# A change to a kernel

A Trainium2 kernel in raw Bass. Each change is traced through the code before it is run; then its result is given, and at the end why.

## The inputs

From the reference program:

~~~python
D_MODEL = 2048
BATCH = 1
SEQ = 256
DEPTH = 1
CHUNK = 64
D_PLE = 256
FOX_HEAD_DIM = 64
FOX_WIDTH = D_MODEL // 2
FOX_HEADS = FOX_WIDTH // FOX_HEAD_DIM
Q_BLOCK = 128
SSD_HEAD_DIM = 64
SSD_WIDTH = D_MODEL // 2
SSD_HEADS = SSD_WIDTH // SSD_HEAD_DIM
SSD_GROUPS = 2
SSD_STATE = 128
SSD_CONV = 4
SSD_CONV_DIM = SSD_WIDTH + 2 * SSD_GROUPS * SSD_STATE
MIX_WIDTH = FOX_WIDTH + SSD_WIDTH
IN_SPLITS = [
    FOX_WIDTH,
    FOX_WIDTH,
    FOX_WIDTH,
    FOX_HEADS,
    SSD_WIDTH,
    SSD_GROUPS * SSD_STATE,
    SSD_GROUPS * SSD_STATE,
    SSD_WIDTH,
    SSD_HEADS,
]
IN_COLS = int(sum(IN_SPLITS))
D_FF = 5632
FFN_CONV = 3
EPS = 1e-6
kernel_name = "hybrid_fox_ssd_convffn_ple"
_drawn_inputs = setup_inputs
def setup_inputs(seed: int = 0) -> dict:
    key = jax.random.key(seed)
    ks = jax.random.split(key, 24)
    f32 = jnp.float32
    def nrm(k, shape, scale):
        return jax.random.normal(k, shape, f32) * scale
    def gain(k, shape):
        return 1.0 + 0.05 * jax.random.normal(k, shape, f32)
    dt0 = jnp.exp(jax.random.uniform(ks[8], (DEPTH, SSD_HEADS), f32,
                                     np.log(1e-3).astype(np.float32), np.log(1e-1).astype(np.float32)))
    dt_bias = dt0 + jnp.log(-jnp.expm1(-dt0))
    return {
        "x": jax.random.normal(ks[0], (BATCH, SEQ, D_MODEL), f32),
        "p": jax.random.normal(ks[1], (DEPTH, BATCH, SEQ, D_PLE), f32),
        "mix_norm_w": gain(ks[2], (DEPTH, D_MODEL)),
        "w_in": nrm(ks[3], (DEPTH, D_MODEL, IN_COLS), D_MODEL ** -0.5),
        "fox_forget_bias": jax.random.uniform(ks[4], (DEPTH, FOX_HEADS), f32, 1.0, 4.0),
        "ssd_conv_w": nrm(ks[5], (DEPTH, SSD_CONV, SSD_CONV_DIM), SSD_CONV ** -0.5),
        "ssd_conv_b": nrm(ks[6], (DEPTH, SSD_CONV_DIM), 0.02),
        "ssd_dt_bias": dt_bias,
        "ssd_A_log": jnp.log(jax.random.uniform(ks[7], (DEPTH, SSD_HEADS), f32, 1.0, 16.0)),
        "ssd_D": gain(ks[9], (DEPTH, SSD_HEADS)),
        "ssd_norm_w": gain(ks[10], (DEPTH, SSD_WIDTH)),
        "w_out": nrm(ks[11], (DEPTH, MIX_WIDTH, D_MODEL), MIX_WIDTH ** -0.5),
        "ffn_norm_w": gain(ks[12], (DEPTH, D_MODEL)),
        "w_gate_up": nrm(ks[13], (DEPTH, D_MODEL, 2 * D_FF), D_MODEL ** -0.5),
        "ffn_conv_w": nrm(ks[14], (DEPTH, FFN_CONV, D_FF), FFN_CONV ** -0.5),
        "ffn_conv_b": nrm(ks[15], (DEPTH, D_FF), 0.02),
        "w_down": nrm(ks[16], (DEPTH, D_FF, D_MODEL), D_FF ** -0.5),
        "ple_norm_w": gain(ks[17], (DEPTH, D_MODEL)),
        "w_ple_gate": nrm(ks[18], (DEPTH, D_MODEL, D_MODEL), D_MODEL ** -0.5),
        "w_ple_proj": nrm(ks[19], (DEPTH, D_PLE, D_MODEL), D_PLE ** -0.5),
        "final_norm_w": gain(ks[20], (D_MODEL,)),
    }
def setup_inputs(seed=0):
    import zlib
    import numpy as np
    out = dict(_drawn_inputs(seed))
    spreads = {}
    factors = {'ssd_conv_b': 3.428, 'ffn_conv_b': 6.964, 'ple_norm_w': 8.0}
    for name, (base, spread) in spreads.items():
        noise = np.random.default_rng([zlib.crc32(name.encode()), seed]).standard_normal(out[name].shape)
        drawn = base * np.exp(spread * noise) if base else spread * noise
        out[name] = __import__('jax').numpy.asarray(drawn.astype(out[name].dtype))
    for name, factor in factors.items():
        out[name] = (out[name] * factor).astype(out[name].dtype)
    return out
~~~

## The kernel

This version passes the check below. Parts that the changes do not touch are left out, as marked.

~~~python
from contextlib import ExitStack
import concourse.bass as bass
from concourse import mybir
F32 = mybir.dt.float32
F32R = mybir.dt.float32r
BF16 = mybir.dt.bfloat16
ALU = mybir.AluOpType
ACT = mybir.ActivationFunctionType
AX_X = mybir.AxisListType.X
P = 128
EPS = 1e-6
MASKED = -1e30
RING = 4
CHUNK = 1024
COLS = 512
MT = COLS // P
# ... lines 17 to 20 left out
def build(nc, x, p, mix_norm_w, w_in, fox_forget_bias, ssd_conv_w, ssd_conv_b, ssd_dt_bias, ssd_A_log,
          ssd_D, ssd_norm_w, w_out, ffn_norm_w, w_gate_up, ffn_conv_w, ffn_conv_b, w_down, ple_norm_w,
          w_ple_gate, w_ple_proj, final_norm_w, out):
    _, T, D = x.shape
    TT = T // P
    KD = D // P
# ... lines 27 to 49 left out
    win_v, wout_v, wgu_v, wdn_v, wpg_v, wpp_v = map(rows, (w_in, w_out, w_gate_up, w_down, w_ple_gate, w_ple_proj))
    class Group:
        def __init__(self, name, view, col, operand, banks, chunks, by_token=False, cols=COLS):
# ... lines 53 to 55 left out
    SET_A, SET_B, SET_C, SET_D = (2, 3), (4, 5), (0, 1), (6, 7)
    KP = KD // 2
    in_cols = [("q0", c_q), ("bc", c_b), ("x0", c_x), ("x1", c_x + COLS), ("k0", c_k), ("q1", c_q + COLS),
               ("k1", c_k + COLS), ("v0", c_v), ("v1", c_v + COLS), ("z0", c_z), ("z1", c_z + COLS)]
    in_groups = []
    for n, c in in_cols:
        banks = lambda: (SET_A, SET_B)[len(in_groups) % 2]
        if n == "q0" or n[0] == "v":
            in_groups.append(Group(n, win_v, c, "h", banks(), KP, n[0] == "v"))
        else:
            for i in range(2):
                in_groups.append(Group(n + "ab"[i], win_v, c + i * HALF, "h", banks(), KP // 2, cols=HALF))
    wide_names = [g.name for g in in_groups if g.wide]
    assert in_groups[-1].banks == SET_A
    OUT_SETS, DOWN_SETS = (SET_B, SET_A, SET_C, SET_D), (SET_C, SET_A, SET_B, SET_D)
    out_groups = [Group(f"o{i}", wout_v, COLS * i, "mix", b, KP, by_token=True) for i, b in enumerate(OUT_SETS)]
    halves = [(g, 0, KP // 2) for g in range(3)] + [(g, KP // 2, KP) for g in range(3)] + [(3, 0, KP)]
    front = [(g, c) for g in in_groups for c in range(g.chunks)]
    front += [(out_groups[g], c) for g, a, b in halves for c in range(a, b)]
    n_ffn = len(front)
    n_down = n_ffn + NU * KU
    KDN = FT // 2
    NDN = D // COLS
    n_ple = n_down + NDN * KDN
    PROJ_AT = 6
    GATE_BANKS, PROJ_BANKS = (SET_C, SET_A), SET_B
    tail = []
    for i in range(NDN):
        pg = Group(f"pg{i}", wpg_v, COLS * i, "h", GATE_BANKS[i % 2], KP, by_token=True)
        tail += [(pg, c) for c in range(KP)]
        tail.insert(-(KP - PROJ_AT), (Group(f"pp{i}", wpp_v, COLS * i, "p", PROJ_BANKS, 1, by_token=True), 0))
# ... lines 87 to 92 stand in the diff
    ctx = ExitStack()
    with ctx:
        def sb(name, shape, dt=F32):
            return ctx.enter_context(nc.sbuf_tensor(name, shape, dt))
        def sem(name):
            return ctx.enter_context(nc.semaphore(name))
        xtok = sb("xtok", [P, TT, D])
        h_parts = sb("h_parts", [P, KD, 2, T], F32R)
        hHi, hLo = h_parts[:, :, 0, :], h_parts[:, :, 1, :]
        w_raw = sb("w_raw", [P, RING, CHUNK])
        w_hi, w_lo = sb("w_hi", [P, RING, CHUNK], F32R), sb("w_lo", [P, RING, CHUNK], F32R)
# ... lines 104 to 106 left out
        par_mix = sb("par_mix", [P, KD])
# ... lines 108 to 170 left out
        bias_tok, a_tok = (at(n, [P, 2 * H], offset=70 * K1 + (12 + i) * 8 * H) for i, n in enumerate(("bias_tok", "a_tok")))
        idle_in = at("idle_in", [P, COLS], BF16, offset=72 * K1)
        mixHi, mixLo = at("mixHi", [P, KD, T], F32R, 0), at("mixLo", [P, KD, T], F32R, 16 * K1)
# ... lines 174 to 180 left out
        gate_x = at("gate_x", [P, TT, COLS], offset=16 * K1)
        pg_sig = at("pg_sig", [P, TT, COLS], offset=20 * K1)
        gain_fin = at("gain_fin", [P, D], offset=24 * K1)
        squares = at("squares", [P, COLS], offset=32 * K1)
        out_ssq = at("out_ssq", [P, TT, NDN], offset=34 * K1)
        last_hi, last_lo = (at(n, [P, KP - 1, CHUNK], F32R, offset=36 * K1 + 4 * CHUNK * (KP - 1) * i)
                            for i, n in enumerate(("last_hi", "last_lo")))
        out_sum, out_root, out_rms = (at(n, [P, TT], offset=34 * K1 + 128 * (i + 1))
                                      for i, n in enumerate(("out_sum", "out_root", "out_rms")))
        unread = at("unread", [P, 1], offset=34 * K1 + 512)
        ps = ctx.enter_context(nc.psum_tensor("ps", [P, 8, 512], F32))
        par_ffn, par_ple = (par[:, 0, i * KD:(i + 1) * KD] for i in range(2))
        o = 2 * KD
        par_ssdn, o = par[:, 0, o:o + WT], o + WT
        par_cb, o = par[:, 0, o:o + CT], o + CT
        par_fb = par[:, 0, o:o + FT]
        par_spans = (o + FT, KC * CT + FT, 2 * FT)
        assert max(par_spans) <= P
        par_cw = [par[:, 1, i * CT:(i + 1) * CT] for i in range(KC)]
        par_fw = [par[:, 1, KC * CT:KC * CT + FT], par[:, 2, 0:FT], par[:, 2, FT:2 * FT]]
        w_landed = [sem(f"w_landed{s}") for s in range(RING)]
        w_hi_made, w_lo_made, w_used = sem("w_hi_made"), sem("w_lo_made"), sem("w_used")
        first_landed, first_hi_made, first_lo_made = map(sem, ("first_landed", "first_hi_made", "first_lo_made"))
        gain_landed, gain_turned, gain_copied = sem("gain_landed"), sem("gain_turned"), sem("gain_copied")
        par_landed, p_landed = sem("par_landed"), sem("p_landed")
        tables_loaded, idle_in_made = sem("tables_loaded"), sem("idle_in_made")
        x_landed = [sem(f"x_landed{j}") for j in range(len(X_PIECES))]
        fd_landed, small_landed, alog_landed = sem("fd_landed"), sem("small_landed"), sem("alog_landed")
# ... lines 209 to 215 stand in the diff
        rms_placed = sem("rms_placed")
        dve_evac = sem("dve_evac")
        part_made, part_added, qk_scaled, qk_landed, conv_first = map(
            sem, ("part_made", "part_added", "qk_scaled", "qk_landed", "conv_first"))
        conv_step, silu_made = sem("conv_step"), sem("silu_made")
        xs_turned, xdt_made, xdt_hi_made, xdt_lo_made = map(sem, ("xs_turned", "xdt_made", "xdt_hi_made", "xdt_lo_made"))
        cb_ready, cb_copied = sem("cb_ready"), sem("cb_copied")
        wfd_hi_made, wfd_lo_made, fd_ready, fd_step, fd_abs, fd_exp, a_exp = map(
            sem, ("wfd_hi_made", "wfd_lo_made", "fd_ready", "fd_step", "fd_abs", "fd_exp", "a_exp"))
        fd_copied, fd_turned, falls_made, falls_turned, cum_made, cum_turned = map(
            sem, ("fd_copied", "fd_turned", "falls_made", "falls_turned", "cum_made", "cum_turned"))
        fox_rows_made, dt_copied = sem("fox_rows_made"), sem("dt_copied")
        d_paired = sem("d_paired")
        ssd_rows_made, ssd_rows_out, falls_bounded = sem("ssd_rows_made"), sem("ssd_rows_out"), sem("falls_bounded")
        q_filled, fox_rows_out, fox_rows_landed = sem("q_filled"), sem("fox_rows_out"), sem("fox_rows_landed")
        spread_landed = [sem(f"spread_landed{s}") for s in range(ROWS_AHEAD)]
        v_hi_made, v_lo_made = sem("v_hi_made"), sem("v_lo_made")
        s_ready, max_made, prob_made, inv_made, prob_normed, prob_turned, prob_hi_made, prob_lo_made = map(
            sem, ("s_ready", "max_made", "prob_made", "inv_made", "prob_normed", "prob_turned", "prob_hi_made", "prob_lo_made"))
        o_ready, y_part_made, y_made = map(sem, ("o_ready", "y_part_made", "y_made"))
        decay_made, m_made, m_hi_made, m_lo_made, yo_ready, yo_part_made, y_summed, ys_made = map(
            sem, ("decay_made", "m_made", "m_hi_made", "m_lo_made", "yo_ready", "yo_part_made", "y_summed", "ys_made"))
        z_scaled, z_made, gated, y_squared, y_sums_made, y_root_made, y_rms_made, y_normed = map(
            sem, ("z_scaled", "z_made", "gated", "y_squared", "y_sums_made", "y_root_made", "y_rms_made", "y_normed"))
        mix_hi_made, mix_lo_made = sem("mix_hi_made"), sem("mix_lo_made")
        ffn_part, ffn_step, ffn_silu, ffn_act, ffn_hi, ffn_lo = map(
            sem, ("ffn_part", "ffn_step", "ffn_silu", "ffn_act", "ffn_hi", "ffn_lo"))
        ffn_out, ffn_gain, gain_fin_landed, stored = map(sem, ("ffn_out", "ffn_gain", "gain_fin_landed", "stored"))
        gate_first, ple_sig, ple_mul, out_added, out_squared, out_gained = map(
            sem, ("gate_first", "ple_sig", "ple_mul", "out_added", "out_squared", "out_gained"))
        out_sum_made, out_root_made, out_rms_made = map(sem, ("out_sum_made", "out_root_made", "out_rms_made"))
        out_final, out_final_act = sem("out_final"), sem("out_final_act")
        block = ctx.enter_context(nc.Block())
        def load_chunk(sp, n, src, q=0):
# ... lines 250 to 255 stand in the diff
            for a in range(2):
                sp.dma_start(w_raw[:, n % RING, a * COLS:(a + 1) * COLS].rearrange("p (b c) -> p b c", b=2),
                             src[:, a, :, :]).then_inc(w_landed[n % RING], 16)
        def landed(n, q):
            in_ffn = n_ffn <= n < n_down
            halves = min(max(n - n_ffn + RING, 0), n_down - n_ffn) // RING
            return w_landed[n % RING], 16 * (n // RING + 1 + halves + q * (2 if in_ffn else 1))
        def parts(n):
            if n_last <= n < n_last + KP - 1:
                return last_hi[:, n - n_last, :], last_lo[:, n - n_last, :]
            return w_hi[:, n % RING, :], w_lo[:, n % RING, :]
        def make_hi(act, n, q=0):
            act.wait_ge(*landed(n, q))
            if RING <= n < n_last:
                act.wait_ge(w_used, n + RING * q - RING + 1)
            elif n >= n_last + KP - 1:
                act.wait_ge(w_used, n_last)
            act.activation(parts(n)[0], w_raw[:, n % RING, :], ACT.Copy).then_inc(w_hi_made, 1)
        def make_lo(dve, n, q=0):
            dve.wait_ge(w_hi_made, n + RING * q + 1)
            hi, lo = parts(n)
            dve.tensor_tensor(lo, w_raw[:, n % RING, :], hi, ALU.subtract).then_inc(w_lo_made, 1)
        def chunk_of(g, c):
            k = CHUNK // g.cols
            return g.view[:, k * c:k * c + k, g.col:g.col + g.cols]
        def multiply_by_pass(pe, n, tiles, bank_of, hi_made, lo_made, turn=None):
            def one_pass(parts_, part):
                for i, k, m, start, stop in tiles:
                    dst = ps[:, bank_of[m // 2], (m % 2) * T:(m % 2) * T + T]
                    mm = pe.matmul(dst, parts_[:, n % RING, i * P:(i + 1) * P], h_parts[:, k, part, :],
                                   start=start and m % 2 == 0 and parts_ is w_hi and part == 0,
                                   stop=stop and parts_ is w_lo, skip_group_check=True)
                return mm
            top_k = max(k for _, k, _, _, _ in tiles)
            pe.wait_ge(*hi_made)
            pe.wait_ge(h_hi_made, top_k + 1)
            one_pass(w_hi, 0)
            pe.wait_ge(h_lo_made, top_k + 1)
            one_pass(w_hi, 1)
            if turn is not None:
                turn()
            pe.wait_ge(*lo_made)
            return one_pass(w_lo, 0)
        def multiply_wide(pe, n, both_of, bank_of, first, last, q=0):
            pe.wait_ge(w_lo_made, n + RING * q + 1)
            tiles = CHUNK // P
            for i in range(tiles):
# ... lines 303 to 307 left out
                mm = pe.matmul(ps[:, bank_of[m], :], hi, both.rearrange("p b t -> p (b t)"),
                               start=False, stop=last and k == tiles // len(bank_of) - 1, skip_group_check=True)
            return mm.then_inc(w_used, 1)
        def pair_tiles(first, last):
            return [(kk, m, first and kk == 0, last and kk == 1) for kk in range(2) for m in range(MT)]
        WIDE_BANKS = ((0, 1, 2, 3), (4, 5, 6, 7))
        def turned_x(norm, k):
            if norm == 0:
                bank, turn = X_BANKS[(k // 2) % len(X_BANKS)], k // 2
            else:
                bank = (OUT_SETS, DOWN_SETS)[norm - 1][k // MT][k % MT // 2]
                turn = KD // 2 + NDN * (norm - 1) + k // MT
            return ps[:, bank, k % 2 * T:(k % 2 + 1) * T], turn + 1
        def multiply_group(pe, n, g, c, only=(0, 1)):
# ... lines 322 to 325 left out
            pe.wait_ge(w_lo_made, n + 1)
            order = [(kk, t) for t in range(TT) for kk in range(2)] if last else [(kk, t) for kk in range(2) for t in range(TT)]
            for i, (kk, t) in enumerate(order):
# ... lines 329 to 335 left out
                mm = pe.matmul(dst, b, hi, start=False, stop=last and kk == 1)
                if g.name[:2] == "pg" and last and i == 1:
                    mm.then_inc(gate_first, 1)
# ... lines 339 to 342 left out
        NORM = KD // 2
# ... lines 344 to 451 left out
        TURN_BANK, SPARE_BANK = 6, 7
        X_BANKS = (0, 1, 6, 7)
        XS_BANKS = (0, 1, 6, 7)
        groups = {g.name: g for g in in_groups + out_groups}
        s_bank = lambda h: S_BANKS[h % 3]
        @block.sync
        def _(sp):
            as_rows = lambda a: a.rearrange("(r p) -> r p", p=P)
# ... lines 460 to 469 stand in the diff
            load_chunk(sp, RING + 1, chunk_of(*front[RING + 1]))
            sp.dma_start(ptok[:, :, :], p[0, 0].rearrange("(t p) c -> p t c", p=P)).then_inc(p_landed, 16)
            sp.dma_start(bias_tok[:, 0:H], fox_forget_bias[0:1, :].to_broadcast([P, H])).then_inc(small_landed, 16)
            sp.dma_start(bias_tok[:, H:2 * H], ssd_dt_bias[0:1, :].to_broadcast([P, H])).then_inc(small_landed, 16)
            sp.dma_start(a_tok[:, H:2 * H], ssd_A_log[0:1, :].to_broadcast([P, H])).then_inc(alog_landed, 16)
            sp.dma_start(d_all[:, :], ssd_D[0:1, :].to_broadcast([P, H])).then_inc(small_landed, 16)
            load_chunk(sp, RING + 2, chunk_of(*front[RING + 2]))
            def param_rows(dst_tile, at_row, src, n):
                sp.dma_start(par_rows[at_row:at_row + n, dst_tile, :], as_rows(src)).then_inc(par_landed, 16)
            row = 0
            for src, n in ((ffn_norm_w[0], KD), (ple_norm_w[0], KD),
# ... lines 481 to 483 left out
            load_chunk(sp, RING + 3, chunk_of(*front[RING + 3]))
            for i in range(KC):
                param_rows(1, i * CT, ssd_conv_w[0, i], CT)
            load_chunk(sp, RING + 4, chunk_of(*front[RING + 4]))
# ... lines 488 to 490 left out
            for n in range(RING + 5, len(front)):
                load_chunk(sp, n, chunk_of(*front[n]))
            gu = wgu_v.rearrange("p k (a n) -> p k a n", a=2)
            for j in range(2):
                for k in range(KU):
                    load_unit_chunk(sp, n_ffn + j * KU + k, gu[:, 2 * k:2 * k + 2, :, j * 2 * P:(j + 1) * 2 * P])
            with sp.Fori(0, NU // 2 - 1) as i:
# ... lines 498 to 502 left out
            for g in range(NDN):
                n0 = n_down + g * KDN
                cols = slice(g * COLS, (g + 1) * COLS)
# ... lines 506 to 510 left out
            for i, (g, c) in enumerate(tail):
                load_chunk(sp, n_ple + i, chunk_of(g, c))
                if i == RING:
                    sp.dma_start(gain_fin[:, :], final_norm_w.rearrange("(a n) -> a n", a=1).to_broadcast([P, D])).then_inc(gain_fin_landed, 16)
            out_v = out[0].rearrange("(t p) n -> p t n", p=P)
            for t in range(TT):
                for i in range(NDN // 2):
                    for finished, j in ((out_final, NDN // 2 + i), (out_final_act, i)):
                        sp.wait_ge(finished, t * (NDN // 2) + i + 1)
                        cols = slice(j * COLS, (j + 1) * COLS)
                        sp.dma_start(out_v[:, t, cols], xtok[:, t, cols]).then_inc(stored, 16)
            sp.wait_ge(stored, 16 * TT * NDN)
        @block.gpsimd
        def _(pool):
# ... lines 525 to 555 left out
            with nc.allow_non_contiguous_dma(reason="the forget and dt columns of w_in are 16 wide"):
                pool.wait_ge(w_lo_made, 3)
                pool.dma_start(w_fd[:, :, 0:H], win_v[:, :, c_f:c_f + H]).then_inc(fd_landed, 16)
                pool.dma_start(w_fd[:, :, H:2 * H], win_v[:, :, c_dt:c_dt + H]).then_inc(fd_landed, 16)
# ... lines 560 to 577 left out
            def ferry(name):
# ... lines 579 to 585 left out
                for e, dst in enumerate((qE, qO) if name[0] == "q" else (kE, kO)):
                    r, at_ = slice(e * HD, (e + 1) * HD), q_place[e](tile) if name[0] == "q" else tile
# ... lines 588 to 603 left out
                if b > 0:
                    linked()
                    link(pool.tensor_tensor(sumsq[:, :, :], sumsq[:, :, :], sq[:, :, :], ALU.add))
            linked()
            pool.tensor_tensor(sumsq[:, 0, :], sumsq[:, 0, :], sumsq[:, 1, :], ALU.add).then_inc(y_squared, 1)
        @block.tensor
        def _(pe):
            def keep_busy(times):
# ... lines 612 to 618 stand in the diff
            def turn_x(b):
                for j, (first, _) in enumerate(X_PIECES):
                    if b == first:
                        pe.wait_ge(x_landed[j], 16)
                if b >= len(X_BANKS):
                    pe.wait_ge(h_lo_made, 2 * (b - len(X_BANKS)) + 2)
                for kk in range(2):
                    for t in range(TT):
# ... lines 627 to 645 stand in the diff
                    turn_x(early + 1)
            def turn_par():
                pe.wait_ge(par_landed, 16 * 12)
                pe.wait_ge(h_lo_made, KD)
                for i, r in enumerate(par_spans):
                    mm = pe.transpose(ps[:, 1, i * P:i * P + r], par_rows[0:r, i, :], ident[0:r, 0:r])
                mm.then_inc(par_turned, 1)
            def turn_p():
                pe.wait_ge(p_landed, 16)
                pe.wait_ge(h_lo_made, KD)
                for kk in range(2):
                    for t in range(TT):
                        mm = pe.transpose(ps[:, 0, kk * T + t * P:kk * T + t * P + P],
                                          ptok[:, t, kk * P:(kk + 1) * P], ident[:, :])
                mm.then_inc(p_turned, 1)
            def spread_rms(norm, bank):
                pe.wait_ge(rms_col_made, norm + 1)
                for t in range(TT):
                    mm = pe.matmul(ps[:, bank, t * P:(t + 1) * P], rms_col[:, t:t + 1].to_broadcast([P, P]), ident[:, :],
                                   start=True, stop=True, skip_group_check=True)
                mm.then_inc(rms_spread, 1)
            def spread_placed(norm, bank):
# ... lines 668 to 673 left out
            def turn_columns(i, banks, new):
                pe.wait_ge(x_new, new)
                for m in range(MT):
                    for t in range(TT):
                        k = MT * i + m
                        mm = pe.transpose(ps[:, banks[m // 2], m % 2 * T + t * P:m % 2 * T + (t + 1) * P],
                                          xtok[:, t, k * P:(k + 1) * P], ident[:, :])
                mm.then_inc(x_turned, 1)
# ... lines 682 to 685 left out
            def fd():
                pe.wait_ge(wfd_lo_made, 1)
                for k in range(KD):
                    pe.matmul(ps[0:4 * H, TURN_BANK, 0:T], w_fd_parts[:, k, :], hHi[:, k, :],
                              start=k == 0, stop=False, skip_group_check=True)
                    mm = pe.matmul(ps[0:2 * H, TURN_BANK, 0:T], w_fd_parts[:, k, 0:2 * H], hLo[:, k, :],
                                   start=False, stop=k == KD - 1, skip_group_check=True)
                mm.then_inc(fd_ready, 1)
            def turn_fd():
                pe.wait_ge(fd_copied, 1)
                for t in range(TT):
                    mm = pe.matmul(ps[:, SPARE_BANK, t * 2 * H:(t + 1) * 2 * H], fd_raw[:, t * P:(t + 1) * P], sel_f[0:4 * H, :],
                                   start=True, stop=True, skip_group_check=True)
                mm.then_inc(fd_turned, 1)
            def turn_falls():
                pe.wait_ge(falls_made, 1)
                for t in range(TT):
                    mm = pe.transpose(ps[0:2 * H, SPARE_BANK, T + t * P:T + (t + 1) * P], fdt[:, 5, t, :], ident[:, :])
                mm.then_inc(falls_turned, 1)
            def cums():
                pe.wait_ge(cum_made, 1)
                for t in range(TT):
                    mm = pe.transpose(ps[:, SPARE_BANK, P + t * 2 * H:P + (t + 1) * 2 * H],
                                      cum[:, t * P:(t + 1) * P], ident[0:2 * H, 0:2 * H])
                mm.then_inc(cum_turned, 1)
            def cb(g):
# ... lines 712 to 716 left out
                for s, l0, width, dst in ((0, 0, T, 0), (1, P, P, T)):
                    mm = pe.matmul(ps[:, SPARE_BANK, dst:dst + width], bcT[:, g, s * P:(s + 1) * P],
                                   bcT[:, G + g, l0:l0 + width], start=True, stop=True, skip_group_check=True)
                mm.then_inc(cb_ready, 1)
            STATE_ORDER = ((probT_hi, 2 * HD, 1), (probT_lo, HD, 1), (probT_lo, HD, 0), (probT_hi, 2 * HD, 0))
            VALUE_ORDER = ((probT_hi, 2 * HD, 0), (probT_hi, 2 * HD, 1), (probT_lo, HD, 1), (probT_lo, HD, 0))
            def fox(i):
                if 2 <= i < H + 2:
# ... lines 725 to 728 left out
                    for b in range(3):
                        mm = pe.transpose(ps[:, TURN_BANK, b * P:(b + 1) * P], prob[:, h % 2, b * P:(b + 1) * P], ident[:, :])
                    mm.then_inc(prob_turned, 1)
                if i >= 3:
# ... lines 733 to 738 left out
                    for n, (probs, width, t) in enumerate(VALUE_ORDER):
                        a, b, dst = ((0, T, 0), (T, 3 * P, P))[t]
                        mm = pe.matmul(ps[0:width, s_bank(h + 1), dst:T], v_parts[:, t, h, 0:width], probs[:, h % 2, a:b],
# ... lines 742 to 761 left out
            def ssd(i):
                if i >= 2:
# ... lines 764 to 769 left out
                    for n, (m, width, t) in enumerate(STATE_ORDER):
                        a, b, dst = ((0, T, 0), (T, 3 * P, P))[t]
                        mm = pe.matmul(ps[0:width, s_bank(h), dst:T], xdt_parts[:, t, h, 0:width], m[:, h % 2, a:b],
                                       start=n == 0, stop=n in (1, 3), skip_group_check=True)
                    mm.then_inc(yo_ready, 1)
            def turn_xs(half):
# ... lines 776 to 782 left out
                for t in range(TT):
                    for j in range(WT // 2):
                        mm = pe.transpose(ps[:, XS_BANKS[TT * half + t], j * P:(j + 1) * P],
# ... lines 786 to 812 left out
            for j in range(2):
                for k in range(KU):
                    if j == 0:
# ... lines 816 to 818 left out
                        pe.wait_ge(h_lo_made, KD + 2 * k + 2)
# ... lines 820 to 834 left out
            for g in range(NDN):
                n0 = n_down + g * KDN
                def chunk(j):
                    n = n0 + j
                    first, last = j == 0, j == KDN - 1
                    pe.wait_ge(w_lo_made, n + 1)
                    order = [(kk, t) for t in range(TT) for kk in range(2)] if last else [(kk, t) for kk in range(2) for t in range(TT)]
                    for kk, t in order:
# ... lines 843 to 847 left out
                        mm = pe.matmul(dst, b, hi, start=False, stop=last and kk == 1)
                    return mm.then_inc(w_used, 1)
# ... lines 850 to 858 left out
            for n, (g, c) in enumerate(tail):
# ... lines 860 to 870 left out
                if g.name == "pg0":
                    pe.wait_ge(h_lo_made, 2 * KD + 2 * c + 2)
                multiply_group(pe, n_ple + n, g, c, (0, 1) if i < NDN - 1 or g.name[:2] == "pp" else (0,))
                if n == TURN_AFTER - 1:
                    turn_down(NDN - 1)
            for n, (g, c) in enumerate(tail):
                if n >= len(tail) - GROUP and g.name[:2] == "pg":
                    multiply_group(pe, n_ple + n, g, c, (1,))
        @block.scalar
        def _(act):
            def copy(dst, src, scale=1.0):
# ... lines 882 to 888 stand in the diff
                    done_ = TT + NDN * TT * (norm - 1) + TT * i + t
                    act.wait_ge(x_new, NDN * TT * (norm - 1) + TT * i + t + 1)
                    act.wait_ge(x_squared, done_)
                    act.activation(sq[:, :, :], xtok[:, t, i * COLS:(i + 1) * COLS], ACT.Square,
                                   accum_out=x_ssq[:, norm - 1, t, i:i + 1]).then_inc(x_squared, 1)
            def root_x(norm):
                if norm == 0:
                    act.wait_ge(x_squared, TT)
                    act.wait_ge(tables_loaded, 1)
                else:
                    act.wait_ge(x_summed, norm)
                act.activation(root[:, T:T + TT], x_sum[:, norm, :], ACT.Sqrt, bias=eps[:, :], scale=1.0 / D).then_inc(root_made, 1)
# ... lines 901 to 904 left out
            def leave_v(g):
                act.wait_ge(w_used, done[g.name] + 1)
                half = int(g.name[1])
                heads = slice(half * H // 2, (half + 1) * H // 2)
                for t in range(TT):
                    act.activation(v_parts[:, t, heads, 0:HD], ps[:, g.banks[t], :].rearrange("p (h d) -> p h d", d=HD),
                                   ACT.Copy, scale=rms_col[:, t:t + 1]).then_inc(v_hi_made, 1)
            def leave_z(b):
                act.wait_ge(z_scaled, b + 1)
                tiles = zT[:, 2 * b:2 * b + 2, :]
                act.activation(tiles, tiles, ACT.Silu).then_inc(z_made, 1)
            def take_part(g):
                i = wide_names.index(g.name)
                act.wait_ge(w_used, done[g.name] + 1)
                if i >= 2:
                    act.wait_ge(*part_freed[wide_names[i - 2]])
                copy(part_of(g)[:, :, :], ps[:, g.banks[0]:g.banks[0] + 2, T:2 * T]).then_inc(part_made, 1)
# ... lines 922 to 929 left out
            def turn_xs(half):
                heads = slice(half * H // 2, (half + 1) * H // 2)
                for t in range(TT):
                    act.wait_ge(xdt_made, TT * half + t + 1)
                    copy(xdt_parts[:, t, heads, 0:HD],
                         xdt[:, t, half * COLS:(half + 1) * COLS].rearrange("p (h d) -> p h d", d=HD)).then_inc(xdt_hi_made, 1)
            def p_hi():
                act.wait_ge(p_turned, 1)
                copy(pHi[:, :, :], ps[:, 0, :]).then_inc(p_hi_made, 1)
            def stats0():
                p_hi()
            def square_x(t):
                for j in range(len(X_PIECES)):
                    act.wait_ge(x_landed[j], 16)
                if t > 0:
                    act.wait_ge(x_squared, t)
                act.activation(x_squares[:, :], xtok[:, t, :], ACT.Square, accum_out=x_sum[:, 0, t:t + 1]).then_inc(x_squared, 1)
# ... lines 947 to 953 left out
            def fox(i):
                if 2 <= i < H + 2:
# ... lines 956 to 959 left out
                    copy(probT_hi[:, h % 2, :], ps[:, TURN_BANK, 0:3 * P]).then_inc(prob_hi_made, 1)
                if i >= 3:
# ... lines 962 to 965 left out
                    copy(y_part[:, h % 2, :], ps[HD:2 * HD, s_bank(h + 1), 0:T]).then_inc(y_part_made, 1)
# ... lines 967 to 974 left out
            def ssd(i):
                if 1 <= i < H + 1:
# ... lines 977 to 980 left out
                    copy(mT_hi[:, h % 2, :], mT[:, h % 2, :]).then_inc(m_hi_made, 1)
                if i >= 2:
# ... lines 983 to 986 left out
                    copy(y_part[:, h % 2, :], ps[HD:2 * HD, s_bank(h), 0:T]).then_inc(yo_part_made, 1)
                if i < H:
# ... lines 989 to 995 left out
                    for t, (a, b) in enumerate(((0, T), (T, 3 * P))):
# ... lines 997 to 1000 left out
            def split_fox(b):
                act.wait_ge(y_made, H)
                copy(mixHi[:, 2 * b:2 * b + 2, :], y_foxT[:, 2 * b:2 * b + 2, :]).then_inc(mix_hi_made, 1)
# ... lines 1004 to 1006 left out
            def split_ssd(b):
                act.wait_ge(y_normed, 2 * b + 2)
                copy(mixHi[:, WT + 2 * b:WT + 2 * b + 2, :], xsT[:, 2 * b:2 * b + 2, :]).then_inc(mix_hi_made, 1)
            def leave_out(i):
                square_columns(1, i)
            def turn_out(i):
                for k in range(MT * i, MT * (i + 1)):
                    make_h(1, k, par_ffn)
            def leave_down(g):
                square_columns(2, g)
            def turn_down(g):
                for k in range(MT * g, MT * (g + 1)):
                    make_h(2, k, par_ple)
# ... lines 1020 to 1039 stand in the diff
                    root_x(0)
                    act.wait_ge(fd_landed, 32)
                    copy(w_fd_parts[:, :, 0:2 * H], w_fd[:, :, :]).then_inc(wfd_hi_made, 1)
                run(act_after, n, steps)
            def ffn_unit_part(u, half, unit_end):
                act.wait_ge(w_used, unit_end)
                act.wait_ge(ffn_out, u + 1)
                for part, a in ((sumsq, 0), (sq, 2)):
                    b = WIDE_BANKS[half][a]
                    copy(part[:, :, :], ps[:, b:b + 2, T:2 * T]).then_inc(ffn_part, 1)
# ... lines 1050 to 1052 left out
            def ffn_unit_hi(u):
                act.wait_ge(ffn_act, u + 1)
                dst = actHi[:, 2 * u:2 * u + 2, :] if isinstance(u, int) else actHi[:, bass.ds(u * 2, 2), :]
                copy(dst, gate_out[:, :, :]).then_inc(ffn_hi, 1)
# ... lines 1057 to 1095 left out
            def ple_sigmoid(i, only=(0, 1)):
                for t in only:
# ... lines 1098 to 1100 left out
                    else:
                        act.wait_ge(w_used, n_ple + GROUP * (i + 1) if i < NDN - 1 else n_last + 1)
# ... lines 1103 to 1106 left out
            def square(i, t):
# ... lines 1108 to 1110 left out
                act.activation(squares[:, :], xtok[:, t, i * COLS:(i + 1) * COLS], ACT.Square,
# ... lines 1112 to 1126 left out
            for t in range(TT):
# ... lines 1128 to 1132 left out
                act.activation(out_root[:, t:t + 1], out_sum[:, t:t + 1], ACT.Sqrt, bias=eps[:, :], scale=1.0 / D).then_inc(out_root_made, 1)
                act.wait_ge(out_gained, TT * (NDN - 1))
                act.wait_ge(out_rms_made, t + 1)
                for i in range(NDN // 2):
                    piece = xtok[:, t, i * COLS:(i + 1) * COLS]
                    copy(piece, piece, out_rms[:, t:t + 1]).then_inc(out_final_act, 1)
                if t == 0:
                    act.activation(unread[:, :], eps[:, :], ACT.Sigmoid).then_inc(tables_loaded, 1)
# ... lines 1141 to 1147 stand in the diff
                for t in range(TT):
                    cols = xtok[:, t, i * COLS:(i + 1) * COLS]
                    dve.tensor_tensor(cols, ps[:, banks[t], :], cols, ALU.add).then_inc(x_new, 1)
            def sum_columns(norm):
                dve.wait_ge(x_squared, TT + NDN * TT * norm)
                dve.reduce_sum(x_sum[:, norm, :], x_ssq[:, norm - 1, :, :], AX_X).then_inc(x_summed, 1)
            def invert_root(norm):
                dve.wait_ge(root_made, norm + 1)
                dve.reciprocal(rms_col[:, :], root[:, T:T + TT]).then_inc(rms_col_made, 1)
            def place_rms(norm):
                dve.wait_ge(rms_col_made, norm + 1)
# ... lines 1159 to 1161 left out
            def copy_rms(norm, bank):
                dve.wait_ge(rms_spread, norm + 1)
# ... lines 1164 to 1166 left out
                dve.wait_ge(rms_made, norm + 1)
# ... lines 1168 to 1178 left out
            def leave_q0():
                dve.wait_ge(w_used, done["q0"] + 1)
# ... lines 1181 to 1186 left out
            def take_part(g):
# ... lines 1188 to 1190 left out
                dve.tensor_tensor(part[:, :, :], ps[:, g.banks[0]:g.banks[0] + 2, 0:T], part[:, :, :], ALU.add).then_inc(part_added, 1)
# ... lines 1192 to 1209 left out
            def stats0():
                dve.wait_ge(p_hi_made, 1)
                dve.tensor_tensor(pLo[:, :, :], pair(0), pHi[:, :, :], ALU.subtract).then_inc(p_lo_made, 1)
# ... lines 1213 to 1314 left out
            def ssd(i):
                if 1 <= i < H + 1:
                    h = i - 1
                    dve.wait_ge(m_hi_made, h + 1)
                    dve.tensor_tensor(mT_lo[:, h % 2, :], mT[:, h % 2, :], mT_hi[:, h % 2, :], ALU.subtract).then_inc(m_lo_made, 1)
# ... lines 1320 to 1337 left out
            def turn_xs(half):
# ... lines 1339 to 1341 left out
                cols = slice(half * COLS, (half + 1) * COLS)
# ... lines 1343 to 1350 left out
                for t in range(TT):
                    dve.wait_ge(xdt_hi_made, TT * half + t + 1)
                    dve.tensor_tensor(xdt_parts[:, t, heads, HD:2 * HD], by_head(xdt[:, t, cols]), xdt_parts[:, t, heads, 0:HD],
                                      ALU.subtract).then_inc(xdt_lo_made, 1)
            def split_fox(b):
                dve.wait_ge(mix_hi_made, b + 1)
                dve.tensor_tensor(mixLo[:, 2 * b:2 * b + 2, :], y_foxT[:, 2 * b:2 * b + 2, :], mixHi[:, 2 * b:2 * b + 2, :],
                                  ALU.subtract).then_inc(mix_lo_made, 1)
            def gate_mul(b):
                dve.wait_ge(ys_made, WT)
                dve.wait_ge(z_made, b + 1)
                tiles = slice(2 * b, 2 * b + 2)
                dve.tensor_tensor(xsT[:, tiles, :], xsT[:, tiles, :], zT[:, tiles, :], ALU.mult).then_inc(gated, 1)
# ... lines 1364 to 1371 left out
            def split_ssd(b):
                dve.wait_ge(mix_hi_made, WT // 2 + b + 1)
                dve.tensor_tensor(mixLo[:, WT + 2 * b:WT + 2 * b + 2, :], xsT[:, 2 * b:2 * b + 2, :],
                                  mixHi[:, WT + 2 * b:WT + 2 * b + 2, :], ALU.subtract).then_inc(mix_lo_made, 1)
            def leave_out(i):
                dve.wait_ge(w_used, done[f"o{i}"] + 1)
                add_columns(i, OUT_SETS[i])
            def turn_out(i):
                for k in range(MT * i, MT * (i + 1)):
                    make_h(1, k, par_ffn)
            def leave_down(g):
                dve.wait_ge(w_used, n_down + (g + 1) * KDN)
                add_columns(g, DOWN_SETS[g])
            def turn_down(g):
                for k in range(MT * g, MT * (g + 1)):
                    make_h(2, k, par_ple)
            def turn_par():
                dve.wait_ge(par_turned, 1)
                for i, r in enumerate(par_spans):
# ... lines 1391 to 1393 left out
                         cumulate=cumulate, make_row=make_row,
                         cums=cums, cb=cb, conv_taps=conv_taps, fox=fox, ssd=ssd, turn_xs=turn_xs,
                         leave_v=leave_v, split_fox=split_fox, gate_mul=gate_mul, gate_norm=gate_norm,
                         scale_ssd=scale_ssd, split_ssd=split_ssd,
                         leave_out=leave_out, turn_out=turn_out)
            dve.memset(idle_in[:, :], 0.0).then_inc(idle_in_made, 1)
            dve.wait_ge(gain_turned, 1)
# ... lines 1401 to 1416 stand in the diff
                    dve.wait_ge(wfd_hi_made, 1)
                    dve.tensor_tensor(w_fd_parts[:, :, 2 * H:4 * H], w_fd[:, :, :], w_fd_parts[:, :, 0:2 * H],
                                      ALU.subtract).then_inc(wfd_lo_made, 1)
                run(dve_after, n, steps)
            def ffn_unit_conv(u, half, b):
                reg = not isinstance(u, int)
                ch = lambda t, e: t[:, bass.ds(u * 2 + e, 1)] if reg else t[:, 2 * u + e:2 * u + e + 1]
                base = u * GATE_STEPS
                buf = gate_in[:, b, :, :]
                banks = WIDE_BANKS[half]
                dve.wait_ge(ffn_part, u * 2 + 1)
                dve.tensor_tensor(buf[:, :, 4:4 + T], ps[:, banks[0]:banks[0] + 2, 0:T], sumsq[:, :, :],
# ... lines 1429 to 1446 left out
            def ffn_unit_act(u, half):
                banks = WIDE_BANKS[half]
                dve.wait_ge(ffn_part, u * 2 + 2)
                dve.tensor_tensor(up[:, :, :], ps[:, banks[2]:banks[2] + 2, 0:T], sq[:, :, :], ALU.add).then_inc(ffn_out, 1)
# ... lines 1451 to 1455 left out
            def ffn_unit_lo(u):
                dve.wait_ge(ffn_hi, u + 1)
                sl = slice(2 * u, 2 * u + 2) if isinstance(u, int) else bass.ds(u * 2, 2)
                dve.tensor_tensor(actLo[:, sl, :], gate_out[:, :, :], actHi[:, sl, :], ALU.subtract).then_inc(ffn_lo, 1)
            def ffn_steps(k, u, half, unit_end):
                if k == U_IN:
                    dve.wait_ge(w_used, unit_end)
# ... lines 1463 to 1511 left out
            def ple_add(i, t):
                dve.wait_ge(ple_mul, TT * i + t + 1)
                cols = xtok[:, t, i * COLS:(i + 1) * COLS]
                dve.tensor_tensor(cols, cols, gate_x[:, t, :], ALU.add).then_inc(out_added, 1)
            def ple_gain(i, t):
# ... lines 1517 to 1519 left out
                cols = xtok[:, t, i * COLS:(i + 1) * COLS]
# ... lines 1521 to 1569 left out
~~~

## The check

Each version is built for the chip and then run in the instruction-level simulator with its race detector on. The run must end, and the outputs must be finite and agree with the reference within bounds. A version can fail by a data race, a semaphore race, a deadlock, NaN or inf, wrong values, a read of memory that it has not written, or a refusal by the build. The simulator fills memory that was never written with NaN and refuses most reads of bytes that still belong to an earlier tile.

## Change 1, to the kernel above

~~~diff
--- before.py
+++ after.py
@@ -87,6 +87,7 @@
     n_last = n_ple + (NDN - 1) * (KP + 1)
     assert n_ffn % RING == 0 and n_down % RING == 0 and n_ple % RING == 0 and NU % 2 == 0 and KU % RING == 0 and KDN % RING == 2
     X_PIECES = [(0, 1), (1, 2)] + [(a, a + 2) for a in range(2, KD // 2, 2)]
+    X_BY_ACT = (1, 2)
     def last_of(steps, base):
         return {g.name: base + i for i, (g, c) in enumerate(steps)}
     done = last_of(front, 0) | last_of(tail, n_ple)
@@ -209,7 +210,7 @@
         pool_step, consts_made, masks_made = sem("pool_step"), sem("consts_made"), sem("masks_made")
         par_turned, par_copied, p_turned, p_hi_made, p_lo_made = map(
             sem, ("par_turned", "par_copied", "p_turned", "p_hi_made", "p_lo_made"))
-        x_turned, x_new = sem("x_turned"), sem("x_new")
+        first_turned, x_turned, x_new = sem("first_turned"), sem("x_turned"), sem("x_new")
         h_hi_made, h_lo_made = sem("h_hi_made"), sem("h_lo_made")
         x_squared, x_summed, root_made, rms_col_made, rms_spread, rms_made = map(
             sem, ("x_squared", "x_summed", "root_made", "rms_col_made", "rms_spread", "rms_made"))
@@ -250,6 +251,12 @@
             if n >= RING:
                 sp.wait_ge(w_lo_made, n + RING * q - RING + 1)
             sp.dma_start(w_raw[:, n % RING, :].rearrange("p (a c) -> p a c", a=src.shape[1]), src).then_inc(w_landed[n % RING], 16)
+        HALVED = 2
+        w_halves = (slice(0, COLS), slice(COLS, CHUNK))
+        def load_halves(sp, n):
+            col = front[n][0].col
+            for kk, signal in enumerate((first_landed, w_landed[n])):
+                sp.dma_start(w_raw[:, n, w_halves[kk]], win_v[:, 2 * n + kk, col:col + COLS]).then_inc(signal, 16)
         def load_unit_chunk(sp, n, src, q=0):
             if n >= RING:
                 sp.wait_ge(w_lo_made, n + RING * q - RING + 1)
@@ -460,10 +467,10 @@
             x_v = x[0].rearrange("(t p) n -> p t n", p=P)
             for j, (a, b) in enumerate(X_PIECES):
                 cols = slice(2 * a * P, 2 * b * P)
-                sp.dma_start(xtok[:, :, cols], x_v[:, :, cols]).then_inc(x_landed[j], 16)
-                if j == 0:
-                    sp.dma_start(w_raw[:, 0, 0:COLS], win_v[:, 0, front[0][0].col:front[0][0].col + COLS]).then_inc(first_landed, 16)
-                    sp.dma_start(w_raw[:, 0, COLS:CHUNK], win_v[:, 1, front[0][0].col:front[0][0].col + COLS]).then_inc(w_landed[0], 16)
+                if j not in X_BY_ACT:
+                    sp.dma_start(xtok[:, :, cols], x_v[:, :, cols]).then_inc(x_landed[j], 16)
+                if j < HALVED:
+                    load_halves(sp, j)
                 elif j < RING:
                     load_chunk(sp, j, chunk_of(*front[j]))
             load_chunk(sp, RING, chunk_of(*front[RING]))
@@ -612,7 +619,7 @@
                 for _ in range(times):
                     pe.matmul(ps[:, 5, :], idle_in[:, 0:P], idle_in[:, :], start=True, stop=True)
             pe.wait_ge(idle_in_made, 1)
-            keep_busy(4)
+            keep_busy(6)
             pe.wait_ge(consts_made, 4)
             pe.wait_ge(gain_landed, 16)
             pe.transpose(ps[:, 4, 0:KD], mix_rows[:, :], ident[0:KD, 0:KD]).then_inc(gain_turned, 1)
@@ -627,19 +634,24 @@
                         k = 2 * b + kk
                         mm = pe.transpose(ps[:, X_BANKS[b % len(X_BANKS)], kk * T + t * P:kk * T + t * P + P],
                                           xtok[:, t, k * P:(k + 1) * P], ident[:, :])
+                    if b == 0 and kk == 0:
+                        mm.then_inc(first_turned, 1)
                 mm.then_inc(x_turned, 1)
+            keep_busy(1)
+            turn_x(0)
             keep_busy(2)
-            turn_x(0)
-            keep_busy(4)
             def multiply_q0(c):
                 g = front[c][0]
                 tiles = [(i, 2 * c + kk, m, first, last) for i, (kk, m, first, last) in
                          enumerate(pair_tiles(c == 0, c == g.chunks - 1))]
-                if c == 0:
-                    multiply_by_pass(pe, 0, tiles[:MT], g.banks, (first_hi_made, 1), (first_lo_made, 1), lambda: turn_x(1))
-                    multiply_by_pass(pe, 0, tiles[MT:], g.banks, (w_hi_made, 1), (w_lo_made, 1)).then_inc(w_used, 1)
+                early = (1, 2, 4, 6)[c] if c < 4 else None
+                if c < HALVED:
+                    multiply_by_pass(pe, c, tiles[:MT], g.banks, (first_hi_made, c + 1), (first_lo_made, c + 1))
+                    multiply_by_pass(pe, c, tiles[MT:], g.banks, (w_hi_made, c + 1), (w_lo_made, c + 1),
+                                     lambda: turn_x(early)).then_inc(w_used, 1)
+                    if c > 0:
+                        turn_x(early + 1)
                     return
-                early = (None, 2, 4, 6)[c] if c < 4 else None
                 multiply_by_pass(pe, c, tiles, g.banks, (w_hi_made, c + 1), (w_lo_made, c + 1),
                                  early and (lambda: turn_x(early))).then_inc(w_used, 1)
                 if early:
@@ -882,7 +894,7 @@
                 return act.activation(dst, src, ACT.Copy, scale=scale)
             def make_h(norm, k, gain):
                 source, turn = turned_x(norm, k)
-                act.wait_ge(x_turned, turn)
+                act.wait_ge(*((first_turned, 1) if norm == 0 and k == 0 else (x_turned, turn)))
                 copy(hHi[:, k, :], source, gain[:, k:k + 1]).then_inc(h_hi_made, 1)
             def square_columns(norm, i):
                 for t in range(TT):
@@ -1020,20 +1032,27 @@
             steps = dict(take_part=take_part, conv_first=conv_first_tap, leave_v=leave_v, leave_z=leave_z, stats0=stats0, fd=fd, fox=fox, ssd=ssd, turn_xs=turn_xs,
                          conv_silu=conv_silu, split_fox=split_fox, gate_norm=gate_norm, split_ssd=split_ssd, leave_out=leave_out, turn_out=turn_out)
             act.dma_start(mix_rows[:, :], mix_norm_w[0].rearrange("(r p) -> r p", p=P)).then_inc(gain_landed, 16)
+            x_v = x[0].rearrange("(t p) n -> p t n", p=P)
+            for j in X_BY_ACT:
+                cols = slice(2 * X_PIECES[j][0] * P, 2 * X_PIECES[j][1] * P)
+                act.dma_start(xtok[:, :, cols], x_v[:, :, cols]).then_inc(x_landed[j], 16)
             act.wait_ge(consts_made, 4)
             copy(root[:, 0:1], eps[:, :]).then_inc(tables_loaded, 1)
             act.wait_ge(gain_copied, 1)
             for n in range(len(front)):
-                if n < NORM:
-                    for k in (2 * n, 2 * n + 1):
-                        make_h(0, k, par_mix)
-                if n == 0:
-                    act.wait_ge(first_landed, 16)
-                    copy(w_hi[:, 0, 0:COLS], w_raw[:, 0, 0:COLS]).then_inc(first_hi_made, 1)
-                    act.wait_ge(w_landed[0], 16)
-                    copy(w_hi[:, 0, COLS:CHUNK], w_raw[:, 0, COLS:CHUNK]).then_inc(w_hi_made, 1)
+                if n < HALVED:
+                    for kk, (arrived, made) in enumerate(((first_landed, first_hi_made), (w_landed[n], w_hi_made))):
+                        make_h(0, 2 * n + kk, par_mix)
+                        act.wait_ge(arrived, 16 * (n + 1) if kk == 0 else 16)
+                        copy(w_hi[:, n, w_halves[kk]], w_raw[:, n, w_halves[kk]]).then_inc(made, 1)
                 else:
+                    if n != HALVED and n < NORM:
+                        make_h(0, 2 * n, par_mix)
+                        make_h(0, 2 * n + 1, par_mix)
                     make_hi(act, n)
+                    if n == HALVED:
+                        make_h(0, 2 * n, par_mix)
+                        make_h(0, 2 * n + 1, par_mix)
                 if n in SQUARE_X_AT:
                     square_x(SQUARE_X_AT.index(n))
                 if n == NORM - 1:
@@ -1141,7 +1160,7 @@
         @block.vector
         def _(dve):
             def make_h(norm, k, gain):
-                dve.wait_ge(h_hi_made, norm * KD + k // 2 * 2 + 2)
+                dve.wait_ge(h_hi_made, k + 1 if norm == 0 and k < 2 * HALVED else norm * KD + k // 2 * 2 + 2)
                 dve.scalar_tensor_tensor(hLo[:, k, :], turned_x(norm, k)[0], gain[:, k:k + 1], hHi[:, k, :],
                                          ALU.mult, ALU.subtract).then_inc(h_lo_made, 1)
             def add_columns(i, banks):
@@ -1401,16 +1420,16 @@
             dve.tensor_copy(par_mix[:, :], ps[:, 4, 0:KD]).then_inc(gain_copied, 1)
             dve.wait_ge(gain_copied, 1)
             for n in range(len(front)):
-                if n < NORM:
-                    for k in (2 * n, 2 * n + 1):
-                        make_h(0, k, par_mix)
-                if n == 0:
-                    dve.wait_ge(first_hi_made, 1)
-                    dve.tensor_tensor(w_lo[:, 0, 0:COLS], w_raw[:, 0, 0:COLS], w_hi[:, 0, 0:COLS], ALU.subtract).then_inc(first_lo_made, 1)
-                    dve.wait_ge(w_hi_made, 1)
-                    dve.tensor_tensor(w_lo[:, 0, COLS:CHUNK], w_raw[:, 0, COLS:CHUNK], w_hi[:, 0, COLS:CHUNK],
-                                      ALU.subtract).then_inc(w_lo_made, 1)
+                if n < HALVED:
+                    for kk, (hi_made, lo_made) in enumerate(((first_hi_made, first_lo_made), (w_hi_made, w_lo_made))):
+                        make_h(0, 2 * n + kk, par_mix)
+                        dve.wait_ge(hi_made, n + 1)
+                        half = w_halves[kk]
+                        dve.tensor_tensor(w_lo[:, n, half], w_raw[:, n, half], w_hi[:, n, half], ALU.subtract).then_inc(lo_made, 1)
                 else:
+                    if n < NORM:
+                        for k in (2 * n, 2 * n + 1):
+                            make_h(0, k, par_mix)
                     make_lo(dve, n)
                 if n == NORM:
                     invert_root(0)
~~~

### Trace

1. The diff, hunk by hunk.
 - `X_BY_ACT = (1, 2)` names two x pieces.
 - New semaphore `first_turned`.
 - `HALVED = 2`, `w_halves` and `load_halves`: four weight DMAs on `first_landed`, `w_landed[0]`, `first_landed`, `w_landed[1]`, into `w_raw` slots 0 and 1.
 - SP loop: x pieces 1 and 2 are skipped, and j=0,1 call `load_halves`.
 - PE: `keep_busy` counts change on bank 5, `turn_x(0)` signals after k=0, and `multiply_q0` halves c=0,1 and moves `turn_x(1)`.
 - ACT: `make_h` waits on `first_turned` for k=0; two x DMAs move to this queue; the loop is reordered for n=0,1,2.
 - DVE: `make_h` waits `k + 1` for k<4; the loop is halved for n=0,1.

2. x pieces. `X_PIECES` is (0,1),(1,2),(2,4),(4,6),(6,8). SP loads j=0,3,4 and ACT loads j=1,2. ACT's `cols` are 256:512 and 512:1024, the same formula as SP's. Each piece has its own `x_landed[j]`, incremented once by 16. ACT issues them before `wait_ge(consts_made, 4)`, so nothing blocks them. A DMA issued from ACT is a plain copy, and the operands are legal. This closes.

3. SP branches. With `if j < HALVED: ... elif j < RING`, j=0,1 load halves, j=2,3 load whole chunks, and j=4 loads no weights. `load_chunk(RING)` follows. Is slot 1 filled correctly? `load_halves(1)` reads rows `2*1+kk`, that is 2 and 3, at q0's column, and `chunk_of` with k=2, c=1 also takes rows 2 and 3. The halves are 0:512 and 512:1024. The bytes match.

4. Counts of `w_landed`. Slots 0 and 1 each get 16 from their second half, so `landed(4)` still expects 32 on slot 0 and `landed(5)` 32 on slot 1. Chunk 4 waits `w_lo_made >= 1`, and DVE gives `w_lo_made` only after the second half's subtract, which follows the first half's in program order. For n=0,1 `w_hi_made` and `w_lo_made` each rise once, so chunk 2 still needs `w_hi_made` 3. These counts close.

5. `first_landed`. It is now incremented by two DMAs:
 `for kk, signal in enumerate((first_landed, w_landed[n]))`, called for n=0 and n=1.
 The consumer is `act.wait_ge(arrived, 16 * (n + 1) if kk == 0 else 16)`. At n=0 ACT waits for 16, then copies `w_raw[:, 0, 0:512]`. At n=1 it waits for 32.
 Does anything hold the n=1 DMA until the n=0 DMA has landed? SP's order is x piece 0, half 0a on `first_landed`, half 0b on `w_landed[0]`, nothing for x at j=1, half 1a on `first_landed`, half 1b. No `sp.wait_ge` stands among them; `load_halves` has none, and the ring wait begins only at `load_chunk(RING)`. Both `first_landed` DMAs are therefore in flight together.
 The Trainium skill's DMA page says that completion is not FIFO per issuing engine, that a DMA's 16 counts come from engines finishing independently, and that two in-flight DMAs sharing a semaphore let a wait for the first pass on the second's counts. Ten counts from 0a and six from 1a make 16 while part of 0a is absent. The wait for 16 can be met by different increments.
 The wait for 32 is the full total and is sound. In the old code `first_landed` had a single DMA, so its wait for 16 was the full count. The printed shared counters such as `fd_landed` (32 from two) and `par_landed` (16 * 12) are waited at totals, while the x pieces have one semaphore each. This suspicion stays open as a fault.

6. `first_turned`. PE order in `turn_x(0)`: k=0 for t=0,1 into bank 0 columns 0:256, then the increment, then k=1 into bank 0 columns 256:512, then `x_turned`. ACT wakes at `first_turned >= 1` and reads bank 0 columns 0:256. Are the bytes safe? Yes, they are disjoint from k=1's columns. Is the bank safe? Nothing orders ACT's read against PE's k=1 write, and the PSUM page says TensorE writing and ScalarE reading one bank and quadrant at once collide even at disjoint columns. This is a second hazard, dependent on overlap in time.

7. DVE `make_h`. For k=0 the wait was 2 (both halves of the bank read by ACT); now it is 1. DVE's read of bank 0 columns 0:256 can run beside PE's k=1 transposes or ACT's read of columns 256:512. For k=2 the wait falls from 4 to 3, so bank 1 can be read by both engines. The same page counts ACT and DVE reads of one bank as colliding. For k=1 and k=3 the thresholds are unchanged at 2 and 4.

8. Deadlock check.
 - ACT: h0, w0a, h1, w0b, h2, w1a, h3, w1b, chunk 2, h4, h5, then chunk 3 after h6, h7.
 - PE c=0: first pass needs `first_hi_made` 1, `h_hi_made` 1, `h_lo_made` 1, `first_lo_made` 1; all come from k=0 work. The second needs h1 and the w0b parts, with `turn_x(1)` run before `lo_made`. h2 needs `x_turned` 2, which follows.
 - c=1: passes need h2, then h3; `turn_x(2)`, then `turn_x(3)`, waiting on x pieces 2 and 3. Then c=2 gives `turn_x(4)`, whose wait is `h_lo_made >= 2`, and `turn_x(5)`, needing 4. h4 and h5 need `x_turned` 3. No circle appears.
 - Chunk 2's `make_hi` before h4 needs only its DMA; DVE does h4, h5 before `make_lo(2)`, and ACT's h4, h5 do not wait on that `make_lo`.

9. `multiply_by_pass` at n=1. `parts_[:, n % RING, i * P:...]` uses slot 1, and tiles `[MT:]` have i=4..7, in the second half. `start` is set only for c=0, kk=0, m even, hi part, as before. Accumulation is unchanged. `keep_busy(1)` writes bank 5, outside q0's SET_A. Bank 4's transpose is separate.

10. Weighing. The deadlock, index and count questions close. Two kinds of fault remain: the wait on `first_landed` for 16 while two unordered DMAs feed it, which follows on every schedule from the program's order, and bank sharing in banks 0 and 1, which depends on overlap and on bank-level checking. The first is the surer, so a semaphore race is the forecast, with a bank conflict the main alternative.

Verdict before the run: it fails with a semaphore race (chance of passing: 10 in 100).

### Result

The version failed with a data race.

~~~text
PsumBankConflict: PSUM bank conflict (core 0): Activation READ(ps) and the earlier PE WRITE(ps) both use PSUM bank 0, partitions 0-31, and nothing orders them: the earlier instruction is PE instruction #12 and engine Activation is only synchronized with PE instructions through #10.
Prior Instruction I-1123 :  PE Matmult out=[dt.float32@ps_set+384:[[4096, 128], [1, 128]]] in=[dt.float32@ident_set:[[128, 128], [1, 128]], dt.float32@xtok_set+2176:[[4096, 128], [1, 128]]] start_tensor_calc=True stop_tensor_calc=True is_transpose=True tile_size=(128, 128) tile_position=(0, 0)  update:S[x_turned]++1
Current Instruction I-5878 : ACT Activation wait:S[first_turned]>=1 out=[dt.float32r@h_parts_set:[[8192, 128], [1, 256]]] in=[dt.float32@ps_set:[[4096, 128], [1, 256]], 0, dt.float32@par_mix_set:[[16, 128], [1, 1]], 0] func=ActivationFunctionType.Copy  update:S[h_hi_made]++1
~~~

## Trying a fix

Step 6 found it: PE instruction #12 is the k=1 transpose at `ps_set+384`, Activation's read at `ps_set` is k=0's, and `first_turned` synchronizes only through #10. The repair waits for the whole bank, restores step 7's pair threshold, and gives step 5's two `first_landed` DMAs separate semaphores.

~~~diff
--- before.py
+++ after.py
@@ -202,5 +202,7 @@
         w_landed = [sem(f"w_landed{s}") for s in range(RING)]
         w_hi_made, w_lo_made, w_used = sem("w_hi_made"), sem("w_lo_made"), sem("w_used")
-        first_landed, first_hi_made, first_lo_made = map(sem, ("first_landed", "first_hi_made", "first_lo_made"))
+        HALVED = 2
+        first_landed = [sem(f"first_landed{s}") for s in range(HALVED)]
+        first_hi_made, first_lo_made = sem("first_hi_made"), sem("first_lo_made")
         gain_landed, gain_turned, gain_copied = sem("gain_landed"), sem("gain_turned"), sem("gain_copied")
         par_landed, p_landed = sem("par_landed"), sem("p_landed")
@@ -211,5 +213,5 @@
         par_turned, par_copied, p_turned, p_hi_made, p_lo_made = map(
             sem, ("par_turned", "par_copied", "p_turned", "p_hi_made", "p_lo_made"))
-        first_turned, x_turned, x_new = sem("first_turned"), sem("x_turned"), sem("x_new")
+        x_turned, x_new = sem("x_turned"), sem("x_new")
         h_hi_made, h_lo_made = sem("h_hi_made"), sem("h_lo_made")
         x_squared, x_summed, root_made, rms_col_made, rms_spread, rms_made = map(
@@ -252,9 +254,8 @@
                 sp.wait_ge(w_lo_made, n + RING * q - RING + 1)
             sp.dma_start(w_raw[:, n % RING, :].rearrange("p (a c) -> p a c", a=src.shape[1]), src).then_inc(w_landed[n % RING], 16)
-        HALVED = 2
         w_halves = (slice(0, COLS), slice(COLS, CHUNK))
         def load_halves(sp, n):
             col = front[n][0].col
-            for kk, signal in enumerate((first_landed, w_landed[n])):
+            for kk, signal in enumerate((first_landed[n], w_landed[n])):
                 sp.dma_start(w_raw[:, n, w_halves[kk]], win_v[:, 2 * n + kk, col:col + COLS]).then_inc(signal, 16)
         def load_unit_chunk(sp, n, src, q=0):
@@ -635,6 +636,4 @@
                         mm = pe.transpose(ps[:, X_BANKS[b % len(X_BANKS)], kk * T + t * P:kk * T + t * P + P],
                                           xtok[:, t, k * P:(k + 1) * P], ident[:, :])
-                    if b == 0 and kk == 0:
-                        mm.then_inc(first_turned, 1)
                 mm.then_inc(x_turned, 1)
             keep_busy(1)
@@ -895,5 +894,5 @@
             def make_h(norm, k, gain):
                 source, turn = turned_x(norm, k)
-                act.wait_ge(*((first_turned, 1) if norm == 0 and k == 0 else (x_turned, turn)))
+                act.wait_ge(x_turned, turn)
                 copy(hHi[:, k, :], source, gain[:, k:k + 1]).then_inc(h_hi_made, 1)
             def square_columns(norm, i):
@@ -1042,7 +1041,7 @@
             for n in range(len(front)):
                 if n < HALVED:
-                    for kk, (arrived, made) in enumerate(((first_landed, first_hi_made), (w_landed[n], w_hi_made))):
+                    for kk, (arrived, made) in enumerate(((first_landed[n], first_hi_made), (w_landed[n], w_hi_made))):
                         make_h(0, 2 * n + kk, par_mix)
-                        act.wait_ge(arrived, 16 * (n + 1) if kk == 0 else 16)
+                        act.wait_ge(arrived, 16)
                         copy(w_hi[:, n, w_halves[kk]], w_raw[:, n, w_halves[kk]]).then_inc(made, 1)
                 else:
@@ -1161,5 +1160,5 @@
         def _(dve):
             def make_h(norm, k, gain):
-                dve.wait_ge(h_hi_made, k + 1 if norm == 0 and k < 2 * HALVED else norm * KD + k // 2 * 2 + 2)
+                dve.wait_ge(h_hi_made, norm * KD + k // 2 * 2 + 2)
                 dve.scalar_tensor_tensor(hLo[:, k, :], turned_x(norm, k)[0], gain[:, k:k + 1], hHi[:, k, :],
                                          ALU.mult, ALU.subtract).then_inc(h_lo_made, 1)
~~~

`x_turned` rises after all four transposes of the bank, so Activation reads none that PE still writes. DVE reads a bank only after Activation has read both halves. Each halved DMA wait now counts one DMA. The semaphore total is unchanged, with `first_turned` gone and one landing semaphore added. The pair waits close no circle, since Activation's h0 to h3 never wait on DVE's products. Left-out lines that use `first_landed` are the main remaining risk. Chance of passing: 90 in 100.

The patched version passed the check.

The pass confirms that the patched version has no unordered bank access that the check finds. The patch cures the fault, giving up only the early k=0 read and DVE's early reads. "Activation's h0 to h3 never wait on DVE's products" is false: h2 needs `x_turned` 2, which PE gives after `h_lo_made` 2. No circle results. The separate `first_landed` semaphores and the restored DVE wait were not tested alone, and nothing was run on a chip.

## Why change 1 failed

The rule that decides the case is the one that the message states: two engines that use one PSUM bank and the same partitions need an order between them, whichever columns they touch. Before the change `act.wait_ge(x_turned, turn)` supplied it, since `x_turned` rises after the last transpose into the bank, and DVE's wait for the pair kept it off a bank that ACT still had to read.

On a chip the Trainium skill's PSUM page says that a TensorE write with a ScalarE read in one bank and quadrant, disjoint columns included, raises `PSUM_COLLISION` and mostly returns wrong data to the reader. Here the k=1 transposes follow the signal at once, so harm is likely; not run.

The trace in hindsight. Step 6 named the exact pair and the right rule, but called it "dependent on overlap in time", and step 10 ranked it below the shared `first_landed`. The message shows that missing order alone is enough for the checker. Printed order also pointed that way, though it does not show where the checker would report the semaphore: in ACT's loop `make_h(0, 2 * n + kk, par_mix)` stands before `act.wait_ge(arrived, ...)`, so the k=0 read comes first on that engine.

Step 5's fault is real by the DMA page: the second DMA's increments are ordered neither after the wait for 16 nor after the increments that it counts. Whether the checker would have flagged it was not run; the patched version removes it with one semaphore per chunk. Step 7's bank sharing is also gone there, by the restored DVE wait.

Step 8 misstates that `turn_x(2)` and `turn_x(3)` wait on x pieces 2 and 3: piece 2 is (2,4), so `turn_x(3)` waits on none, and piece 3 is awaited by `turn_x(4)`. The no-deadlock finding stands.

To carry over. When a signal is moved earlier so that a reader starts on part of a PSUM bank, check whether the writer still has instructions for that same bank and the same partitions after the signal, with nothing to order them against the read; disjoint columns do not help. When two faults are found, mend both: the message names only one.
